# Reworked start of the mixers phase: finer pieces for the first activation and weight splits, all squares on the Scalar engine, an early activation, renumbered semaphores

A Trainium2 kernel in raw Bass, reviewed for correctness before it was run.

## The reference

~~~python
import jax, jax.numpy as jnp
from jax import lax
import numpy as np
D_MODEL = 1024
BATCH = 1
SEQ = 1024
DEPTH = 2
POOL_WIDTH = 512
POOL_WINDOWS = (2, 4, 8, 16)
POOL_GROUP = POOL_WIDTH // len(POOL_WINDOWS)
CONV_WIDTH = 512
CONV_K = 3
AB_IN = 2 * POOL_WIDTH + 4 * CONV_WIDTH
AB_MIX = POOL_WIDTH + CONV_WIDTH
MLA_HEADS = 16
QK_NOPE = 64
QK_ROPE = 32
V_HEAD = 64
Q_LORA = 768
KV_LORA = 256
QK_HEAD = QK_NOPE + QK_ROPE
MLA_WIDTH = MLA_HEADS * V_HEAD
C_IN = Q_LORA + KV_LORA + QK_ROPE + MLA_WIDTH
ROPE_THETA = 10000.0
Q_BLOCK = 128
EPS = 1e-6
N_EVEN = (DEPTH + 1) // 2
N_ODD = DEPTH // 2
kernel_name = "hybrid_pool_shortconv_mla_trunk"
def rms_norm(x, g):
    xf = x.astype(jnp.float32)
    y = xf * lax.rsqrt(jnp.mean(xf * xf, axis=-1, keepdims=True) + EPS)
    return (y * g.astype(jnp.float32)).astype(x.dtype)
def pool_mixer(u, w, scale):
    B, S, _ = u.shape
    uf = u.astype(jnp.float32)
    cs = jnp.cumsum(uf, axis=1)
    t = jnp.arange(1, S + 1, dtype=jnp.float32)[None, :, None]
    diffs = []
    for g, win in enumerate(POOL_WINDOWS):
        sl = slice(g * POOL_GROUP, (g + 1) * POOL_GROUP)
        csg = cs[..., sl]
        lag = jnp.pad(csg, ((0, 0), (win, 0), (0, 0)))[:, :S]
        mean = (csg - lag) / jnp.minimum(t, float(win))
        diffs.append(mean - uf[..., sl])
    d = jnp.stack(diffs, axis=2).astype(u.dtype)
    y = jnp.einsum('bsgc,gcd->bsgd', d, w).reshape(B, S, POOL_WIDTH)
    return y * scale
def short_conv_mixer(h, b_gate, c_gate, w):
    S = h.shape[1]
    u = c_gate * h
    up = jnp.pad(u, ((0, 0), (CONV_K - 1, 0), (0, 0)))
    conv = w[0] * up[:, 0:S]
    for k in range(1, CONV_K):
        conv = conv + w[k] * up[:, k:k + S]
    return b_gate * conv
def even_layer(x, norm_g, w_in, pool_w, pool_scale, conv_w, w_out):
    h = rms_norm(x, norm_g)
    proj = h @ w_in
    u_a, z_a, h_b, b_b, c_b, z_b = jnp.split(
        proj, [POOL_WIDTH, 2 * POOL_WIDTH, 2 * POOL_WIDTH + CONV_WIDTH,
               2 * POOL_WIDTH + 2 * CONV_WIDTH, 2 * POOL_WIDTH + 3 * CONV_WIDTH], axis=-1)
    y_a = pool_mixer(u_a, pool_w, pool_scale) * jax.nn.silu(z_a)
    y_b = short_conv_mixer(h_b, b_b, c_b, conv_w) * jax.nn.silu(z_b)
    return x + jnp.concatenate([y_a, y_b], axis=-1) @ w_out
def rope_tail(q, cos, sin):
    q_n, q_r = q[..., :QK_NOPE], q[..., QK_NOPE:]
    half = QK_ROPE // 2
    x1, x2 = q_r[..., :half], q_r[..., half:]
    c, s = cos[:, :, None, :], sin[:, :, None, :]
    rot = jnp.concatenate([x1 * c - x2 * s, x1 * s + x2 * c], axis=-1)
    return jnp.concatenate([q_n, rot.astype(q.dtype)], axis=-1)
def causal_attention(q, k, v):
    B, S, H, _ = q.shape
    n_blocks = S // Q_BLOCK
    k_idx = jnp.arange(S)
    scale = QK_HEAD ** -0.5
    def block(i):
        start = i * Q_BLOCK
        qb = lax.dynamic_slice_in_dim(q, start, Q_BLOCK, axis=1)
        s = jnp.einsum('bqhd,bkhd->bhqk', qb, k,
                       preferred_element_type=jnp.float32) * scale
        q_idx = start + jnp.arange(Q_BLOCK)
        s = jnp.where(k_idx[None, :] <= q_idx[:, None], s, -jnp.inf)
        p = jax.nn.softmax(s, axis=-1)
        return jnp.einsum('bhqk,bkhd->bqhd', p.astype(v.dtype), v)
    o = lax.map(block, jnp.arange(n_blocks))
    return o.transpose(1, 0, 2, 3, 4).reshape(B, S, H * V_HEAD)
def odd_layer(x, cos, sin, norm_g, w_in, q_lat_g, w_uq, kv_lat_g, w_ukv,
              q_head_g, k_head_g, w_out):
    B, S, _ = x.shape
    h = rms_norm(x, norm_g)
    c_q, c_kv, k_rope, z = jnp.split(
        h @ w_in, [Q_LORA, Q_LORA + KV_LORA, Q_LORA + KV_LORA + QK_ROPE], axis=-1)
    q = (rms_norm(c_q, q_lat_g) @ w_uq).reshape(B, S, MLA_HEADS, QK_HEAD)
    kv = (rms_norm(c_kv, kv_lat_g) @ w_ukv).reshape(B, S, MLA_HEADS, QK_NOPE + V_HEAD)
    k_nope, v = kv[..., :QK_NOPE], kv[..., QK_NOPE:]
    k = jnp.concatenate(
        [k_nope, jnp.broadcast_to(k_rope[:, :, None, :], (B, S, MLA_HEADS, QK_ROPE))], axis=-1)
    q = rope_tail(rms_norm(q, q_head_g), cos, sin)
    k = rope_tail(rms_norm(k, k_head_g), cos, sin)
    o = causal_attention(q, k, v)
    return x + (o * jax.nn.silu(z)) @ w_out
def setup_inputs(seed: int = 0) -> dict:
    key = jax.random.key(seed)
    ks = jax.random.split(key, 17)
    nrm = jax.random.normal
    f32 = jnp.float32
    x = nrm(ks[0], (BATCH, SEQ, D_MODEL), f32)
    offset = jax.random.randint(ks[1], (BATCH, 1), 0, 1024, dtype=jnp.int32)
    positions = (offset + jnp.arange(SEQ, dtype=jnp.int32)[None, :]).astype(jnp.int32)
    return {
        "x": x,
        "positions": positions,
        "norm_ab": 1.0 + 0.02 * nrm(ks[2], (N_EVEN, D_MODEL), f32),
        "w_in_ab": nrm(ks[3], (N_EVEN, D_MODEL, AB_IN), f32) * D_MODEL ** -0.5,
        "pool_w": nrm(ks[4], (N_EVEN, len(POOL_WINDOWS), POOL_GROUP, POOL_GROUP), f32) * POOL_GROUP ** -0.5,
        "pool_scale": 1.0 + 0.1 * nrm(ks[5], (N_EVEN, POOL_WIDTH), f32),
        "conv_w": nrm(ks[6], (N_EVEN, CONV_K, CONV_WIDTH), f32) * CONV_K ** -0.5,
        "w_out_ab": nrm(ks[7], (N_EVEN, AB_MIX, D_MODEL), f32) * AB_MIX ** -0.5,
        "norm_c": 1.0 + 0.02 * nrm(ks[8], (N_ODD, D_MODEL), f32),
        "w_in_c": nrm(ks[9], (N_ODD, D_MODEL, C_IN), f32) * D_MODEL ** -0.5,
        "q_lat_norm": 1.0 + 0.02 * nrm(ks[10], (N_ODD, Q_LORA), f32),
        "w_uq": nrm(ks[11], (N_ODD, Q_LORA, MLA_HEADS * QK_HEAD), f32) * Q_LORA ** -0.5,
        "kv_lat_norm": 1.0 + 0.02 * nrm(ks[12], (N_ODD, KV_LORA), f32),
        "w_ukv": nrm(ks[13], (N_ODD, KV_LORA, MLA_HEADS * (QK_NOPE + V_HEAD)), f32) * KV_LORA ** -0.5,
        "q_head_norm": 1.0 + 0.02 * nrm(ks[14], (N_ODD, QK_HEAD), f32),
        "k_head_norm": 1.0 + 0.02 * nrm(ks[15], (N_ODD, QK_HEAD), f32),
        "w_out_c": nrm(ks[16], (N_ODD, MLA_WIDTH, D_MODEL), f32) * MLA_WIDTH ** -0.5,
    }
def reference(x, positions, norm_ab, w_in_ab, pool_w, pool_scale, conv_w, w_out_ab,
              norm_c, w_in_c, q_lat_norm, w_uq, kv_lat_norm, w_ukv, q_head_norm,
              k_head_norm, w_out_c):
    inv_freq = ROPE_THETA ** (-jnp.arange(0, QK_ROPE, 2, dtype=jnp.float32) / QK_ROPE)
    ang = positions.astype(jnp.float32)[..., None] * inv_freq
    cos, sin = jnp.cos(ang), jnp.sin(ang)
    for layer in range(DEPTH):
        i = layer // 2
        if layer % 2 == 0:
            x = even_layer(x, norm_ab[i], w_in_ab[i], pool_w[i], pool_scale[i],
                           conv_w[i], w_out_ab[i])
        else:
            x = odd_layer(x, cos, sin, norm_c[i], w_in_c[i], q_lat_norm[i], w_uq[i],
                          kv_lat_norm[i], w_ukv[i], q_head_norm[i], k_head_norm[i],
                          w_out_c[i])
    return x
_drawn_inputs = setup_inputs
def setup_inputs(seed=0):
    import zlib
    import numpy as np
    out = dict(_drawn_inputs(seed))
    spreads = {}
    factors = {'norm_ab': 3.122,
     'norm_c': 8.0,
     'q_lat_norm': 8.0,
     'kv_lat_norm': 8.0,
     'q_head_norm': 8.0,
     'k_head_norm': 8.0}
    for name, (base, spread) in spreads.items():
        noise = np.random.default_rng([zlib.crc32(name.encode()), seed]).standard_normal(out[name].shape)
        drawn = base * np.exp(spread * noise) if base else spread * noise
        out[name] = __import__('jax').numpy.asarray(drawn.astype(out[name].dtype))
    for name, factor in factors.items():
        out[name] = (out[name] * factor).astype(out[name].dtype)
    return out
~~~

## The kernel before

This version passed the check below.

Parts that the change does not touch are left out, as marked.

~~~python
from contextlib import ExitStack
import concourse.bass as bass
import numpy as np
from concourse import mybir
F32 = mybir.dt.float32
F32R = mybir.dt.float32r
I32 = mybir.dt.int32
F16 = mybir.dt.float16
ACT = mybir.ActivationFunctionType
ALU = mybir.AluOpType
AX_X = mybir.AxisListType.X
P = 128
BANK = 512
S = 1024
D = 1024
NT = S // P
NK = D // P
WINDOWS = (2, 4, 8, 16)
GROUPS = len(WINDOWS)
MIX = 512
AB_IN = 6 * MIX
CONV_K = 3
HEADS, NOPE, ROPE, VH = 16, 64, 32, 64
QKH = NOPE + ROPE
HALF = ROPE // 2
Q_LORA, KV_LORA = 768, 256
KQ, KKV = Q_LORA // P, KV_LORA // P
Q_COLS = HEADS * QKH
KV_COLS = HEADS * (NOPE + VH)
Z_COL = Q_LORA + KV_LORA + ROPE
C_IN = Z_COL + HEADS * VH
THETA = 10000.0
EPS = 1e-6
SCALE = float(QKH) ** -0.5
MASKED = -1e30
PAIRS = HEADS // 2
ORDER = (7, 3, 6, 2, 5, 1, 4, 0)
BLK = 2 * P
UP = 2.0 ** 12
TINY = 1e-30
HPG = 4
VGROUPS = HEADS // HPG
V_TOP = 2.0 ** 14
KVG, QG = HPG * (NOPE + VH), HPG * QKH
GROUP_W = KKV * KVG + KQ * QG
# ... lines 46 to 56 left out
RSQRT_STEPS = 10
def rsqrt(nc, link, y, t, x):
    link(nc.vector.tensor_scalar(y.bitcast(I32), x.bitcast(I32), -0.5, float(0x5F3759DF), ALU.mult, ALU.add))
    for _ in range(3):
        link(nc.vector.tensor_tensor(t, y, y, ALU.mult))
        link(nc.vector.scalar_tensor_tensor(t, t, -0.5, x, ALU.mult, ALU.mult))
        link(nc.vector.scalar_tensor_tensor(y, t, 1.5, y, ALU.add, ALU.mult))
def three_passes(nc, out, w_hi, w_lo, a_hi, a_lo, first, last):
    nc.tensor.matmul(out, w_hi, a_hi, start=first, stop=False)
    nc.tensor.matmul(out, w_hi, a_lo, start=False, stop=False)
    return nc.tensor.matmul(out, w_lo, a_hi, start=False, stop=last)
def phase(nc, name):
    ctx = ExitStack()
    def sb(n, shape, dt=F32):
        return ctx.enter_context(nc.sbuf_tensor(f"{name}_{n}", shape, dt))
    def ps(n, shape):
        return ctx.enter_context(nc.psum_tensor(f"{name}_{n}", shape, F32))
    def sem(n):
        return ctx.enter_context(nc.semaphore(f"{name}_{n}"))
    return ctx, sb, ps, sem
def mixers(nc, x_t, gamma, w_in, pool_w, pool_scale, conv_w, ident, mask, act_hi, act_lo, y, w_out, w_next, w_next_in,
           early_w, early_hi, early_lo):
    ctx, sb, ps, sem = phase(nc, "mix")
    with ctx:
        FIRST = 3
# ... lines 82 to 102 left out
        count = sb("count", [P, max(WINDOWS)])
        inv = sb("inv", [P, max(WINDOWS)])
        head = sb("head", [P, max(WINDOWS)])
        gam = sb("gam", [P, NK])
        ms = sb("ms", [P, NT])
        rstd = sb("rstd", [P, NT])
        tmp = sb("tmp", [P, NT])
        x_sb = y
        proj = ps("proj", [P, FIRST, S])
        pooled = ps("pooled", [P, S])
        w_loaded = [sem(f"w_loaded{n}") for n in range(FIRST)]
        early_loaded = [sem(f"early_loaded{n}") for n in range(FIRST)]
        filled, shaped, gamma_in = sem("filled"), sem("shaped"), sem("gamma_in")
        x_in = [sem(f"x_in{k}") for k in range(NK)]
        x_high, x_done = sem("x_high"), sem("x_done")
        act_squared, pool_squared, added = sem("act_squared"), sem("pool_squared"), sem("added")
        summed, spread_ready, spread, rstd_set = sem("summed"), sem("spread_ready"), sem("spread"), sem("rstd_set")
        small = [sem(f"small{n}") for n in range(3)]
        hi_done, lo_done, proj_ready, evacuated = sem("hi_done"), sem("lo_done"), sem("proj_ready"), sem("evacuated")
        silued = sem("silued")
        counted, d_ready, pool_ready, mixed = sem("counted"), sem("d_ready"), sem("pool_ready"), sem("mixed")
        chain, pw_high, pw_done = sem("chain"), sem("pw_high"), sem("pw_done")
        N = 6 * GROUPS
        dest = [u, za, hb, bb, cb, zb]
        w_rows = w_in.rearrange("(k p) n -> p k n", p=P)
        ACT_SQ = NK // 2
        def weight(m, which):
            early = 3 <= m < 6
            tile = ((early_w, early_hi, early_lo) if early else (w, w_hi, w_lo))[which]
            return tile[:, m % FIRST]
        def square_of(k):
            return dest[k % 6]
        with nc.Block() as block:
            @block.sync
            def _(sp):
                def load_x(k):
                    sp.dma_start(x_sb[:, k, :], x_t[k * P:(k + 1) * P, :]).then_inc(x_in[k], 16)
                def load(m, j, col):
                    sp.wait_ge(proj_ready, m + 1)
                    sp.dma_start(w[:, j % FIRST], w_rows[:, :, col]).then_inc(w_loaded[j % FIRST], 16)
                def first(j):
                    sp.dma_start(weight(j, 0), w_rows[:, :, j * MIX:j * MIX + P]).then_inc(
                        w_loaded[j] if j < FIRST else early_loaded[j - FIRST], 16)
                load_x(0)
                first(0)
                first(1)
# ... lines 149 to 155 left out
                    for j in range(6):
                        load(6 * g + j, j, bass.ds(sp.snap(g * P + j * MIX), P))
                for k in range(NK):
                    sp.dma_start(w_next[:, k, :], w_out[k * P:(k + 1) * P, :]).then_inc(w_next_in, 16)
            @block.gpsimd
            def _(pool):
                nc.gpsimd.memset(ones[:], 1.0).then_inc(filled, 1)
                pool.wait_ge(filled, 3)
                nc.gpsimd.affine_select(out=ident[:], in_=ident[:], compare_op=ALU.not_equal, fill=1.0,
                                        base=0, pattern=[[-1, P]], channel_multiplier=1).then_inc(shaped, 1)
                tri = mask[:, S - P:S]
                nc.gpsimd.affine_select(out=tri, in_=tri, compare_op=ALU.is_ge, fill=MASKED,
                                        base=0, pattern=[[-1, P]], channel_multiplier=1)
                nc.gpsimd.iota(count[:], pattern=[[1, max(WINDOWS)]], base=1, channel_multiplier=0,
                               allow_small_or_imprecise_dtypes=True).then_inc(counted, 1)
                for k in range(ACT_SQ, NK):
                    pool.wait_ge(x_in[k], 16)
                    if k >= 6:
                        pool.wait_ge(added, k - 5)
                    nc.gpsimd.tensor_tensor(square_of(k)[:], x_sb[:, k, :], x_sb[:, k, :], ALU.mult).then_inc(pool_squared, 1)
            @block.scalar
            def _(act):
                with nc.allow_non_contiguous_dma(reason="a few scalars per channel"):
                    act.dma_start(gam[:], gamma.rearrange("(k p) -> p k", p=P)).then_inc(gamma_in, 16)
                act.sem_inc(proj_ready, FIRST)
                def high(m):
                    if m < FIRST:
                        act.wait_ge(w_loaded[m], 16)
                    elif m < 6:
                        act.wait_ge(early_loaded[m - FIRST], 16)
                    else:
                        act.wait_ge(w_loaded[m % FIRST], 16 * (m // FIRST))
                        act.wait_ge(proj_ready, m + 1)
                    nc.scalar.activation(weight(m, 1), weight(m, 0), ACT.Copy).then_inc(hi_done, 1)
                def x_split(k):
                    act.wait_ge(x_in[k], 16)
                    if k == 0:
                        act.wait_ge(gamma_in, 16)
                    nc.scalar.activation(act_hi[:, k, :], x_sb[:, k, :], ACT.Copy, scale=gam[:, k:k + 1]).then_inc(x_high, 1)
                def square(k):
                    nc.scalar.activation(square_of(k)[:], x_sb[:, k, :], ACT.Square).then_inc(act_squared, 1)
                for k in range(NK):
                    x_split(k)
                    if k < FIRST:
                        high(k)
                    if 1 <= k <= ACT_SQ:
                        square(k - 1)
                high(FIRST)
                act.dma_start(pw[:], pool_w.rearrange("g c d -> c g d")).then_inc(small[0], 16)
                with nc.allow_non_contiguous_dma(reason="a few scalars per channel"):
                    act.dma_start(scl[:], pool_scale.rearrange("(g p) -> p g", p=P)).then_inc(small[1], 16)
                    act.dma_start(cw[:], conv_w.rearrange("k (g p) -> p k g", p=P)).then_inc(small[2], 16)
                act.wait_ge(spread, 1)
                nc.scalar.activation(rstd_all[:], pooled[:], ACT.Copy).then_inc(rstd_set, 1)
                act.wait_ge(small[0], 16)
                for m in range(N):
                    if m % 6 == 0:
                        if m:
                            act.wait_ge(pw_done, m // 6)
                            act.wait_ge(pool_ready, m // 6)
                        nc.scalar.activation(pw_hi[:], pw[:, m // 6], ACT.Copy).then_inc(pw_high, 1)
                    if FIRST - 1 <= m < N - 2:
                        high(m + 2)
                    if m % 6 in (1, 5):
                        act.wait_ge(evacuated, m + 1)
                        nc.scalar.activation(dest[m % 6][:], dest[m % 6][:], ACT.Silu).then_inc(silued, 1)
            @block.vector
            def _(dve):
                nc.vector.memset(ident[:], 0.0).then_inc(filled, 1)
                nc.vector.memset(mask[:], 0.0).then_inc(filled, 1)
                link = Chain(dve, chain)
                def low(m):
                    dve.wait_ge(hi_done, m + 1)
                    nc.vector.tensor_tensor(weight(m, 2), weight(m, 0), f32(weight(m, 1)),
                                            ALU.subtract).then_inc(lo_done, 1)
                def x_low(k):
                    dve.wait_ge(x_high, k + 1)
                    nc.vector.scalar_tensor_tensor(act_lo[:, k, :], x_sb[:, k, :], gam[:, k:k + 1], f32(act_hi[:, k, :]),
                                                   ALU.mult, ALU.subtract).then_inc(x_done, 1)
                def add_square(k):
                    total = sums[:, 0]
                    if k < ACT_SQ:
                        dve.wait_ge(act_squared, k + 1)
                    else:
                        dve.wait_ge(pool_squared, k - ACT_SQ + 1)
                    if k > 1:
                        dve.wait_ge(added, k - 1)
                    nc.vector.tensor_tensor(total, square_of(0)[:] if k == 1 else total, square_of(k)[:],
                                            ALU.add).then_inc(added, 1)
                dve.wait_ge(gamma_in, 16)
                for k in range(NK):
                    x_low(k)
                    if k < FIRST:
                        low(k)
                    if k >= 2:
                        add_square(k - 1)
                add_square(NK - 1)
                low(FIRST)
                dve.wait_ge(summed, 1)
                link(nc.vector.tensor_scalar(ms[:], pooled[:, :NT], 1.0 / D, EPS, ALU.mult, ALU.add))
                rsqrt(nc, link, rstd[:], tmp[:], ms[:])
                diagonal = sums[:, 1].rearrange("p (t c) -> p t c", t=NT)
                dve.wait_ge(shaped, 1)
                nc.vector.tensor_tensor(diagonal, ident[:].unsqueeze(1).to_broadcast([P, NT, P]),
                                        rstd[:].unsqueeze(2).to_broadcast([P, NT, P]), ALU.mult).then_inc(spread_ready, 1)
                dve.wait_ge(counted, 1)
                dve.wait_ge(small[1], 16)
                dve.wait_ge(small[2], 16)
                dve.wait_ge(rstd_set, 1)
                def pool_sums(g, m):
                    win = WINDOWS[g]
                    src, n = u, 0
# ... lines 268 to 282 left out
                    link(nc.vector.tensor_copy(d_hi[:], other))
                    nc.vector.tensor_tensor(d_lo[:], other, f32(d_hi[:]), ALU.subtract).then_inc(d_ready, 1)
                def conv(g):
                    ch, acc = sums[:, 0], sums[:, 1]
# ... lines 287 to 294 left out
                for m in range(N):
                    if FIRST <= m < N - 1 and m % 6 != 2:
                        low(m + 1)
                    g = m // 6
                    dve.wait_ge(proj_ready, m + FIRST + 1)
                    nc.vector.tensor_tensor(dest[m % 6][:], proj[:, m % FIRST], rstd_all[:], ALU.mult).then_inc(evacuated, 1)
                    if m % 6 == 1:
                        dve.wait_ge(evacuated, m + 1)
                        dve.wait_ge(pw_high, g + 1)
                        nc.vector.tensor_tensor(pw_lo[:], pw[:, g], f32(pw_hi[:]), ALU.subtract).then_inc(pw_done, 1)
                        pool_sums(g, m + 2)
                    if m % 6 == 4:
# ... lines 307 to 309 left out
                        dve.wait_ge(silued, 2 * g + 1)
                        nc.vector.scalar_tensor_tensor(y[:, g, :], pooled[:], scl[:, g:g + 1], za[:],
                                                       ALU.mult, ALU.mult).then_inc(mixed, 1)
                    if m % 6 == 5:
                        dve.wait_ge(silued, 2 * g + 2)
                        nc.vector.tensor_tensor(y[:, GROUPS + g, :], sums[:, 1], zb[:], ALU.mult)
            @block.tensor
            def _(pe):
                def project(m, k, c):
                    cols = slice(c * BANK, (c + 1) * BANK)
                    return three_passes(nc, proj[:, m % FIRST, cols], weight(m, 1)[:, k], weight(m, 2)[:, k],
                                        act_hi[:, k, cols], act_lo[:, k, cols], k == 0, k == NK - 1)
                def project_group(g, j0):
                    for j in range(j0, 6):
                        m = 6 * g + j
                        pe.wait_ge(lo_done, m + 1)
                        pe.wait_ge(evacuated, m - FIRST + 1)
                        for c in range(2):
                            for k in range(NK):
                                last = project(j if isinstance(g, int) else 6 + j, k, c)
                        last.then_inc(proj_ready, 1)
                        if j == 4:
                            pool_map(g)
                def pool_map(g):
                    pe.wait_ge(pw_done, g + 1)
                    pe.wait_ge(d_ready, g + 1)
                    if not isinstance(g, int):
                        pe.wait_ge(mixed, g)
                    for c in range(2):
                        cols = slice(c * BANK, (c + 1) * BANK)
                        last = three_passes(nc, pooled[:, cols], pw_hi[:], pw_lo[:],
                                            d_hi[:, cols], d_lo[:, cols], True, True)
                    last.then_inc(pool_ready, 1)
                def token_sums():
                    pe.wait_ge(added, NK - 1)
                    for t in range(NT):
                        last = nc.tensor.matmul(pooled[:, t:t + 1], sums[:, 0, t * P:(t + 1) * P], ones[:, 0:1],
                                                start=True, stop=True)
                    last.then_inc(summed, 1)
                def spread_rstd():
                    pe.wait_ge(spread_ready, 1)
                    for c in range(2):
                        cols = slice(c * BANK, (c + 1) * BANK)
                        last = nc.tensor.matmul(pooled[:, cols], ones[:], sums[:, 1, cols], start=True, stop=True)
                    last.then_inc(spread, 1)
                for k in range(NK):
                    pe.wait_ge(x_done, k + 1)
                    for j in range(FIRST):
                        if k == 0:
                            pe.wait_ge(lo_done, j + 1)
                        for c in range(2):
                            last = project(j, k, c)
                        if k == NK - 1:
                            last.then_inc(proj_ready, 1)
                    if k == NK - 4:
                        token_sums()
                    if k == NK - 2:
                        spread_rstd()
                project_group(0, FIRST)
                with pe.Fori(1, GROUPS) as g:
                    project_group(g, 0)
class Weights:
    def __init__(self, nc, keep, name):
        self.nc = nc
        self.w = keep.enter_context(nc.sbuf_tensor(f"{name}_w", [P, 2, NK, P], F32))
        self.w_hi = keep.enter_context(nc.sbuf_tensor(f"{name}_w_hi", [P, 2, NK, P], F32R))
        self.w_lo = keep.enter_context(nc.sbuf_tensor(f"{name}_w_lo", [P, 2, NK, P], F32R))
        self.w_loaded = [keep.enter_context(nc.semaphore(f"{name}_w_loaded{n}")) for n in range(2)]
        self.hi_done = keep.enter_context(nc.semaphore(f"{name}_hi_done"))
        self.lo_done = keep.enter_context(nc.semaphore(f"{name}_lo_done"))
    def load(self, sp, w_in, m, slot, col):
        sp.wait_ge(self.lo_done, m + 1)
        sp.dma_start(self.w[:, slot], w_in.rearrange("(k p) n -> p k n", p=P)[:, :, col]).then_inc(
            self.w_loaded[slot], 16)
    def high(self, act, m, proj_ready=None):
        act.wait_ge(self.w_loaded[m % 2], 16 * (m // 2 + 1))
        if proj_ready is not None:
            act.wait_ge(proj_ready, m + 1)
        self.nc.scalar.activation(self.w_hi[:, m % 2], self.w[:, m % 2], ACT.Copy).then_inc(self.hi_done, 1)
    def low(self, dve, m):
        dve.wait_ge(self.hi_done, m + 1)
        self.nc.vector.tensor_tensor(self.w_lo[:, m % 2], self.w[:, m % 2], f32(self.w_hi[:, m % 2]),
                                     ALU.subtract).then_inc(self.lo_done, 1)
def output_projection(nc, name, features, res_dram, dest, w, w_hi, w_lo, w_in, norm=None, following=None):
    ctx, sb, ps, sem = phase(nc, name)
    with ctx:
        a_hi = sb("a_hi", [P, 2, NK, P], F32R)
        a_lo = sb("a_lo", [P, 2, NK, P], F32R)
        SLOTS = 3
# ... lines 399 to 417 left out
        with nc.Block() as block:
            @block.sync
            def _(sp):
# ... lines 421 to 428 left out
                for t in range(NT):
                    n = t % SLOTS
                    sp.wait_ge(added, t + 3)
                    sp.dma_start(dest[t * P:(t + 1) * P, :], res[:, n, :]).then_inc(stored[n], 16)
                    if t and t - 1 + SLOTS < NT:
# ... lines 434 to 441 left out
            def _(act):
                if norm:
                    act.dma_start(gam[:], gamma.to_broadcast([P, D])).then_inc(gamma_in, 16)
                def split_features(t, ks=slice(0, NK)):
                    if t >= 2:
                        act.wait_ge(projected, t - 1)
                    nc.scalar.activation(a_hi[:, t % 2, ks], features[:, ks, t * P:(t + 1) * P],
                                         ACT.Copy).then_inc(a_high, 1)
                split_features(0, slice(0, NK // 2))
                for k in range(NK):
                    if k == 1:
                        split_features(0, slice(NK // 2, NK))
                    act.wait_ge(w_in, 16 * NK)
                    nc.scalar.activation(w_hi[:, k, :], w[:, k, :], ACT.Copy).then_inc(w_high, 1)
                split_features(1)
                for t in range(NT):
                    if norm:
                        act.wait_ge(added, t + 3)
                        if t:
                            act.wait_ge(squared, t)
                        nc.scalar.activation(squares[:], res[:, t % SLOTS, :], ACT.Square,
                                             accum_out=ss[:, t:t + 1]).then_inc(squared, 1)
                    if t + 2 < NT:
                        split_features(t + 2)
                    if norm:
                        act.wait_ge(turned, t + 1)
                        nc.scalar.activation(act_hi[:, :, t * P:(t + 1) * P], tp[:], ACT.Copy).then_inc(act_high, 1)
                    if following and t in (2, 3):
                        following[1].high(act, t - 2)
            @block.vector
            def _(dve):
# ... lines 473 to 475 left out
                def low_features(t, half=1):
                    ks = slice(0, NK) if t else slice(half * NK // 2, (half + 1) * NK // 2)
                    dve.wait_ge(a_high, t + half + 1)
                    nc.vector.tensor_tensor(a_lo[:, t % 2, ks], features[:, ks, t * P:(t + 1) * P],
                                            f32(a_hi[:, t % 2, ks]), ALU.subtract).then_inc(a_done, 1)
                low_features(0, 0)
                for k in range(NK):
# ... lines 483 to 485 left out
                    nc.vector.tensor_tensor(w_lo[:, k, :], w[:, k, :], f32(w_hi[:, k, :]),
                                            ALU.subtract).then_inc(w_done, 1)
                low_features(1)
                if norm:
                    link = Chain(dve, scalars)
                    dve.wait_ge(gamma_in, 16)
                for t in range(NT):
                    n = t % SLOTS
                    dve.wait_ge(res_in[n], 16 * (t // SLOTS + 1))
                    dve.wait_ge(projected, t + 1)
                    nc.vector.tensor_tensor(res[:, n, :], out[:, t % 2, :], res[:, n, :], ALU.add).then_inc(added, 1)
                    if norm:
                        one = slice(t, t + 1)
                        dve.wait_ge(squared, t + 1)
                        link(nc.vector.tensor_scalar(ms[:, one], ss[:, one], 1.0 / D, EPS, ALU.mult, ALU.add))
                        rsqrt(nc, link, rstd[:, one], tmp[:, one], ms[:, one])
# ... lines 502 to 505 left out
                    if norm:
                        dve.wait_ge(act_high, t + 1)
                        cols = slice(t * P, (t + 1) * P)
                        nc.vector.tensor_tensor(act_lo[:, :, cols], tp[:], f32(act_hi[:, :, cols]),
                                                ALU.subtract).then_inc(act_done, 1)
                    if following and t in (2, 3):
                        following[1].low(dve, t - 2)
            @block.tensor
            def _(pe):
# ... lines 515 to 521 left out
                for t in range(NT):
                    pe.wait_ge(a_done, t + 2 if t else 1)
                    pe.wait_ge(added, t + 1)
                    for k in range(NK):
                        if t == 0 and k == NK // 2:
# ... lines 527 to 536 left out
                if following:
                    early, ps_next = following[1], following[2]
                    pe.wait_ge(act_done, NT // 2)
                    for m in range(2):
                        pe.wait_ge(early.lo_done, m + 3)
                        pe.wait_ge(added, NT + 1 + m)
                        for k in range(NK):
                            if m and k == 3:
# ... lines 545 to 547 left out
def latent_projection(nc, w_in, positions, q_lat_g, kv_lat_g, q_head_g, k_head_g, ident, act_hi, act_lo,
# ... lines 549 to 551 left out
    with ctx:
# ... lines 553 to 590 left out
        LAT = KQ + KKV
        N = LAT + 1 + NK
        TOP_AT, SPREAD_AT = 2 * NT + P, 2 * NT + 2 * P
        with nc.Block() as block:
# ... lines 595 to 607 left out
            @block.gpsimd
            def _(pool):
                for j in range(HALF):
                    f = float(np.float32(THETA ** (-2.0 * j / ROPE)))
                    nc.gpsimd.memset(freq[:, j:j + 1], f).then_inc(freq_set, 1)
                nc.gpsimd.memset(ones[:], 1.0).then_inc(ones_set, 1)
                nc.gpsimd.memset(ones_row[:], 1.0).then_inc(ones_set, 1)
                for n, m in enumerate([1, 2, 3, 4, 5, 7]):
                    if n:
                        pool.wait_ge(summed, n)
                    pool.wait_ge(squared, m + 1)
                    total = sq[:, 0 if m < KQ else 1, :]
                    nc.gpsimd.tensor_tensor(total, total, squares[:], ALU.add).then_inc(summed, 1)
            @block.scalar
            def _(act):
                act.sem_inc(evacuated, 2)
                with nc.allow_non_contiguous_dma(reason="a few scalars per channel or token"):
                    act.dma_start(gam[:, :KQ], q_lat_g.rearrange("(k p) -> p k", p=P)).then_inc(gam_in[0], 16)
                    act.dma_start(gam[:, KQ:], kv_lat_g.rearrange("(k p) -> p k", p=P)).then_inc(gam_in[1], 16)
                    act.dma_start(pos_i[:], positions.rearrange("(t p) -> p t", p=P)).then_inc(small_in[0], 16)
                act.dma_start(head_g[:, 0], q_head_g.to_broadcast([P, QKH])).then_inc(small_in[1], 16)
# ... lines 629 to 631 left out
                for m in range(N):
# ... lines 633 to 642 left out
                    if m < LAT:
# ... lines 644 to 646 left out
                        else:
                            sq_dst = squares[:]
                            before = m - 1 if m < KQ else m - 2
                            if before:
                                act.wait_ge(summed, before)
                        nc.scalar.activation(sq_dst, src, ACT.Square).then_inc(squared, 1)
                        act.wait_ge(squared, m + 1)
                        act.sem_inc(evacuated, 1)
                        if m == 2:
                            act.wait_ge(reduced, 2)
                            nc.scalar.activation(trig[:], red[:], ACT.Sin).then_inc(trig_done, 1)
                    elif m == LAT:
                        nc.scalar.activation(krt[0:ROPE, :], src[0:ROPE, :], ACT.Copy).then_inc(evacuated, 1)
                    else:
                        nc.scalar.activation(gate[:, m - LAT - 1, :], src, ACT.Silu).then_inc(evacuated, 1)
# ... lines 662 to 741 left out
            def _(pe):
                def tile(m, slot, chunks=range(2)):
                    pe.wait_ge(lo_done, m + 3)
                    pe.wait_ge(evacuated, m + 1)
                    for c in chunks:
# ... lines 747 to 781 left out
TURN = float(np.float32(1.0 / (2.0 * np.pi)))
ROUND = float(1.5 * 2 ** 23)
PI = float(np.nextafter(np.float32(np.pi), np.float32(0)))
# ... lines 785 to 791 left out
TWO_PI = _two_pi_parts()
def heads_and_attention(nc, w_ukv, w_uq, w_raw, w_place, w_in, latent, lat_lo, rms_qkv, rms_v, q_tab, k_rope, k_rope_ss,
                        gain, qk_d, v_d, score_scale, v_unscale, ident, mask, gate, w_out, w_next, w_next_in):
    ctx, sb, ps, sem = phase(nc, "heads")
    with ctx:
        G = HEADS // HPG
        UNITS = G * NT
        XSLOTS, VSLOTS, LAG = 8, 4, 2
        LATE, LATE_LOW = UNITS - 4, UNITS - 5
        AHEAD, BEHIND, TURN_LAG, PIECES = 2, 2, 5, 6
# ... lines 802 to 837 left out
        HALF_T = 2 * S * 2
# ... lines 839 to 872 left out
        QUAD = 4
# ... lines 874 to 882 left out
        NCH = len(chunks)
# ... lines 884 to 908 left out
        N = HEADS * NT
# ... lines 910 to 913 left out
        PER_HEAD = sum(len(pieces(i)) for i in range(NT))
# ... lines 915 to 950 left out
        with nc.Block() as block:
# ... lines 952 to 1015 left out
            def _(act):
                def weight_high(g, chunk):
# ... lines 1018 to 1021 left out
                    nc.scalar.activation(weight(kv_hi, uq_hi, g, chunk), weight(kv_raw, uq_raw, g, chunk),
                                         ACT.Copy).then_inc(w_high, 1)
                def kv_split(c):
                    nc.scalar.activation(kv_features(lat_hi, c), kv_features(latent, c), ACT.Copy).then_inc(akv_high, 1)
                def q_split(t):
                    nc.scalar.activation(q_features(lat_hi, t), q_features(latent, t), ACT.Copy).then_inc(aq_high, 1)
                def head_split(w):
                    act.wait_ge(turned, w + 1)
                    if w >= 2:
                        act.wait_ge(y_stored[w % 2], 16 * (w // 2))
                    else:
                        act.wait_ge(cleared, 1)
                    nc.scalar.activation(y[:, w % 2, :, :, :QKH], x[:, w % XSLOTS], ACT.Copy).then_inc(y_high, 1)
                def exponentials(n):
                    h, i = tile_of(n)
                    row = probs(n, 0, (i + 1) * P)
                    act.wait_ge(s_free, n + 1)
                    nc.scalar.activation(row, row, ACT.Exp, bias=neg_max[:, h % 2, i:i + 1], scale=-1.0,
                                         accum_out=total[:, h % 2, i:i + 1]).then_inc(exp_done, 1)
                def high(n, k):
                    width = len(pieces(tile_of(n)[1])[k]) * P
                    q = piece_no(n, k)
# ... lines 1044 to 1046 left out
                    nc.scalar.activation(pt_hi[:, q % PIECES, :width], t_ps[:, banks[("piece", n, k)] % 3, :width],
                                         ACT.Copy).then_inc(pt_high, 1)
                def copy_out(g):
                    act.wait_ge(pv_done, piece_no(4 * g + 3, len(pieces(ORDER[(4 * g + 3) % NT])) - 1) + 1)
                    if g >= 2:
                        act.wait_ge(o_summed, g - 1)
                    nc.scalar.activation(o_raw[:, g % 2], o_ps[:, g % 2], ACT.Copy,
                                         scale=v_unscale[:, g // (2 * HPG):g // (2 * HPG) + 1]).then_inc(o_copied, 1)
                kv_split(0)
                for chunk in kv_chunks:
# ... lines 1057 to 1060 left out
                for u in range(UNITS):
# ... lines 1062 to 1069 left out
                    nc.scalar.activation(v[:, u % VSLOTS], kv_view(u)[:, :, NOPE:], ACT.Copy,
                                         scale=rms_v[:, g, t:t + 1]).then_inc(v_done, 1)
                    if u >= XSLOTS:
                        act.wait_ge(y_low, u - XSLOTS + 1)
# ... lines 1074 to 1076 left out
                    nc.scalar.activation(k_squares(u), kv_view(u)[:, :, :NOPE], ACT.Square,
                                         scale=rms_kv).then_inc(kv_squared, 1)
                    if g == 0 and t + 1 < NT:
                        if t == 1:
# ... lines 1081 to 1083 left out
                    nc.scalar.activation(x[:, u % XSLOTS, 0], q_view(u), ACT.Copy, scale=rms_q)
                    nc.scalar.activation(q_squares(u), q_view(u), ACT.Square, scale=rms_q).then_inc(q_squared, 1)
                    if g + 1 < G:
                        for chunk in when.get(t, ()):
# ... lines 1088 to 1102 left out
            def _(dve):
                link = Chain(dve, chain)
                def weight_low(g, chunk):
                    dve.wait_ge(w_high, NCH * g + chunks.index(chunk) + 1)
                    nc.vector.tensor_tensor(weight(kv_lo, uq_lo, g, chunk), weight(kv_raw, uq_raw, g, chunk),
                                            f32(weight(kv_hi, uq_hi, g, chunk)), ALU.subtract).then_inc(w_done, 1)
                def kv_split(c):
                    dve.wait_ge(akv_high, c + 1)
                    nc.vector.tensor_tensor(kv_features(lat_lo, c), kv_features(latent, c),
                                            f32(kv_features(lat_hi, c)), ALU.subtract).then_inc(akv_done, 1)
                def q_split(t):
                    dve.wait_ge(aq_high, t + 1)
                    nc.vector.tensor_tensor(q_features(lat_lo, t), q_features(latent, t),
                                            f32(q_features(lat_hi, t)), ALU.subtract).then_inc(aq_done, 1)
                def root(b):
                    t0 = b * QUAD % NT
# ... lines 1119 to 1125 left out
                    dve.sem_inc(rooted, 1)
                def scale(w):
                    q, k = x[:, w % XSLOTS, 0], x[:, w % XSLOTS, 1, :, :NOPE]
                    nc.vector.tensor_tensor(q, q, roots(w, 0).to_broadcast([P, HPG, QKH]), ALU.mult)
                    nc.vector.tensor_tensor(k, k, roots(w, 1).to_broadcast([P, HPG, NOPE]), ALU.mult).then_inc(scaled, 1)
                def head_split(w):
                    dve.wait_ge(y_high, w + 1)
                    nc.vector.tensor_tensor(y[:, w % 2, :, :, P:P + QKH], x[:, w % XSLOTS], y[:, w % 2, :, :, :QKH],
                                            ALU.subtract).then_inc(y_low, 1)
                def maxima(n):
                    h, i = tile_of(n)
# ... lines 1137 to 1140 left out
                    nc.vector.tensor_tensor_reduce(probs(n, 0, width), scores(i, 0, width), mask[:, S - width:],
                                                   score_scale[:], 3e38, ALU.add, ALU.min,
                                                   neg_max[:, h % 2, i:i + 1]).then_inc(s_free, 1)
                def low(n, k):
                    width = len(pieces(tile_of(n)[1])[k]) * P
                    q = piece_no(n, k)
                    dve.wait_ge(pt_high, q + 1)
                    nc.vector.tensor_tensor(pt_lo[:, q % PIECES, :width], t_ps[:, banks[("piece", n, k)] % 3, :width],
                                            pt_hi[:, q % PIECES, :width], ALU.subtract).then_inc(pt_low, 1)
                def inverse(g):
                    h = g // 2
# ... lines 1152 to 1364 left out
def hybrid_trunk(nc, x, x_t, positions, norm_ab, w_in_ab, pool_w, pool_scale, conv_w, w_out_ab, norm_c, w_in_c,
                 q_lat_norm, w_uq, kv_lat_norm, w_ukv, q_head_norm, k_head_norm, w_out_c, out):
    x1_d = nc.dram_tensor("x1_scratch", [S, D], F32, kind="Internal").ap()
    qk_d = nc.dram_tensor("qk_scratch", [S, 2, HEADS * BLK], F16, kind="Internal").ap()
    v_d = nc.dram_tensor("v_scratch", [S, HEADS * VH], F32, kind="Internal").ap()
    with ExitStack() as keep:
        def sb(n, shape, dt=F32, ctx=keep):
            return ctx.enter_context(nc.sbuf_tensor(n, shape, dt))
# ... lines 1373 to 1382 left out
        BIG = NK * S * 4
        base = -(-nc.sbuf_base // 32) * 32
        sb("arena01", [P, 2, NK, S])
        w_out0_in = keep.enter_context(nc.semaphore("w_out0_in"))
        w_out1_in = keep.enter_context(nc.semaphore("w_out1_in"))
        def big(n, name, dt=F32):
            return nc.alloc_sbuf_tensor_at(name, [P, NK, S], dt, offset=base + n * BIG)
        w_kv_in = keep.enter_context(nc.semaphore("w_kv_in"))
        with ExitStack() as layers:
# ... lines 1392 to 1400 left out
            lat_ps = layers.enter_context(nc.psum_tensor("lat_proj", [P, 2, S], F32))
# ... lines 1402 to 1415 left out
        with nc.sbuf_tensor("w_out1_hi", [P, NK, D], F32R) as w_hi:
            output_projection(nc, "out1", gate, x1_d, out[0], w_out1, w_hi, big(1, "w_out1_lo", F32R), w_out1_in)
INPUTS = ["x", "x_t", "positions", "norm_ab", "w_in_ab", "pool_w", "pool_scale", "conv_w", "w_out_ab", "norm_c",
          "w_in_c", "q_lat_norm", "w_uq", "kv_lat_norm", "w_ukv", "q_head_norm", "k_head_norm", "w_out_c"]
def kernel(**inputs):
# ... lines 1421 to 1424 left out
    for name in INPUTS:
        a = np.ascontiguousarray(inputs["x"][0].T if name == "x_t" else inputs[name])
        arrays[f"in_{name}"] = a
        args.append(nc.dram_tensor(f"in_{name}", a.shape, mybir.dt.from_np(a.dtype), kind="ExternalInput").ap())
    out = nc.dram_tensor("out_x", (1, S, D), F32, kind="ExternalOutput").ap()
# ... lines 1430 to 1433 left out
~~~

## The change

The change aims to start the first matmuls of the mixers phase sooner. The first feature tile is split in two column halves, and each of the first three weight tiles is split into its first k-slice and the rest, so TensorE can begin on small pieces. The squares for the RMS norm that GpSimd computed (k = 4 to 7) move to ScalarE, and the semaphore counts are renumbered to match. A tiny Copy on ScalarE at the start is meant to bring up the activation path while the loads are still in flight.

~~~diff
--- before.py
+++ after.py
@@ -114,9 +114,9 @@
         early_loaded = [sem(f"early_loaded{n}") for n in range(FIRST)]
         filled, shaped, gamma_in = sem("filled"), sem("shaped"), sem("gamma_in")
         x_in = [sem(f"x_in{k}") for k in range(NK)]
         x_high, x_done = sem("x_high"), sem("x_done")
-        act_squared, pool_squared, added = sem("act_squared"), sem("pool_squared"), sem("added")
+        squared, added, warmed = sem("squared"), sem("added"), sem("warmed")
         summed, spread_ready, spread, rstd_set = sem("summed"), sem("spread_ready"), sem("spread"), sem("rstd_set")
         small = [sem(f"small{n}") for n in range(3)]
         hi_done, lo_done, proj_ready, evacuated = sem("hi_done"), sem("lo_done"), sem("proj_ready"), sem("evacuated")
         silued = sem("silued")
@@ -124,13 +124,14 @@
         chain, pw_high, pw_done = sem("chain"), sem("pw_high"), sem("pw_done")
         N = 6 * GROUPS
         dest = [u, za, hb, bb, cb, zb]
         w_rows = w_in.rearrange("(k p) n -> p k n", p=P)
-        ACT_SQ = NK // 2
         def weight(m, which):
             early = 3 <= m < 6
             tile = ((early_w, early_hi, early_lo) if early else (w, w_hi, w_lo))[which]
             return tile[:, m % FIRST]
+        halves = [slice(0, BANK), slice(BANK, S)]
+        first_k, later_k = slice(0, 1), slice(1, NK)
         def square_of(k):
             return dest[k % 6]
         with nc.Block() as block:
             @block.sync
@@ -167,40 +168,48 @@
                 nc.gpsimd.affine_select(out=tri, in_=tri, compare_op=ALU.is_ge, fill=MASKED,
                                         base=0, pattern=[[-1, P]], channel_multiplier=1)
                 nc.gpsimd.iota(count[:], pattern=[[1, max(WINDOWS)]], base=1, channel_multiplier=0,
                                allow_small_or_imprecise_dtypes=True).then_inc(counted, 1)
-                for k in range(ACT_SQ, NK):
-                    pool.wait_ge(x_in[k], 16)
-                    if k >= 6:
-                        pool.wait_ge(added, k - 5)
-                    nc.gpsimd.tensor_tensor(square_of(k)[:], x_sb[:, k, :], x_sb[:, k, :], ALU.mult).then_inc(pool_squared, 1)
             @block.scalar
             def _(act):
                 with nc.allow_non_contiguous_dma(reason="a few scalars per channel"):
                     act.dma_start(gam[:], gamma.rearrange("(k p) -> p k", p=P)).then_inc(gamma_in, 16)
                 act.sem_inc(proj_ready, FIRST)
+                act.wait_ge(filled, 2)
+                nc.scalar.activation(tmp[:], mask[:, :NT], ACT.Copy).then_inc(warmed, 1)
+                def first_high(j, ks):
+                    act.wait_ge(w_loaded[j], 16)
+                    nc.scalar.activation(w_hi[:, j, ks], w[:, j, ks], ACT.Copy).then_inc(hi_done, 1)
                 def high(m):
-                    if m < FIRST:
-                        act.wait_ge(w_loaded[m], 16)
-                    elif m < 6:
+                    if m < 6:
                         act.wait_ge(early_loaded[m - FIRST], 16)
                     else:
                         act.wait_ge(w_loaded[m % FIRST], 16 * (m // FIRST))
                         act.wait_ge(proj_ready, m + 1)
                     nc.scalar.activation(weight(m, 1), weight(m, 0), ACT.Copy).then_inc(hi_done, 1)
-                def x_split(k):
+                def x_split(k, cols=slice(0, S)):
                     act.wait_ge(x_in[k], 16)
-                    if k == 0:
-                        act.wait_ge(gamma_in, 16)
-                    nc.scalar.activation(act_hi[:, k, :], x_sb[:, k, :], ACT.Copy, scale=gam[:, k:k + 1]).then_inc(x_high, 1)
+                    nc.scalar.activation(act_hi[:, k, cols], x_sb[:, k, cols], ACT.Copy, scale=gam[:, k:k + 1]).then_inc(x_high, 1)
                 def square(k):
-                    nc.scalar.activation(square_of(k)[:], x_sb[:, k, :], ACT.Square).then_inc(act_squared, 1)
-                for k in range(NK):
+                    if k >= 6:
+                        act.wait_ge(added, k - 5)
+                    nc.scalar.activation(square_of(k)[:], x_sb[:, k, :], ACT.Square).then_inc(squared, 1)
+                act.wait_ge(gamma_in, 16)
+                x_split(0, halves[0])
+                first_high(0, first_k)
+                x_split(0, halves[1])
+                first_high(1, first_k)
+                first_high(2, first_k)
+                x_split(1)
+                for j in range(FIRST):
+                    first_high(j, later_k)
+                    square(j)
+                    if j < 2:
+                        x_split(j + 2)
+                for k in range(4, NK):
                     x_split(k)
-                    if k < FIRST:
-                        high(k)
-                    if 1 <= k <= ACT_SQ:
-                        square(k - 1)
+                    square(k - 1)
+                square(NK - 1)
                 high(FIRST)
                 act.dma_start(pw[:], pool_w.rearrange("g c d -> c g d")).then_inc(small[0], 16)
                 with nc.allow_non_contiguous_dma(reason="a few scalars per channel"):
                     act.dma_start(scl[:], pool_scale.rearrange("(g p) -> p g", p=P)).then_inc(small[1], 16)
@@ -224,33 +233,41 @@
                 nc.vector.memset(ident[:], 0.0).then_inc(filled, 1)
                 nc.vector.memset(mask[:], 0.0).then_inc(filled, 1)
                 link = Chain(dve, chain)
                 def low(m):
-                    dve.wait_ge(hi_done, m + 1)
+                    dve.wait_ge(hi_done, m + FIRST + 1)
                     nc.vector.tensor_tensor(weight(m, 2), weight(m, 0), f32(weight(m, 1)),
                                             ALU.subtract).then_inc(lo_done, 1)
-                def x_low(k):
-                    dve.wait_ge(x_high, k + 1)
-                    nc.vector.scalar_tensor_tensor(act_lo[:, k, :], x_sb[:, k, :], gam[:, k:k + 1], f32(act_hi[:, k, :]),
-                                                   ALU.mult, ALU.subtract).then_inc(x_done, 1)
+                def first_low(j, ks, done):
+                    dve.wait_ge(hi_done, done)
+                    nc.vector.tensor_tensor(w_lo[:, j, ks], w[:, j, ks], f32(w_hi[:, j, ks]), ALU.subtract).then_inc(lo_done, 1)
+                def x_low(k, done, cols=slice(0, S)):
+                    dve.wait_ge(x_high, done)
+                    nc.vector.scalar_tensor_tensor(act_lo[:, k, cols], x_sb[:, k, cols], gam[:, k:k + 1],
+                                                   f32(act_hi[:, k, cols]), ALU.mult, ALU.subtract).then_inc(x_done, 1)
                 def add_square(k):
                     total = sums[:, 0]
-                    if k < ACT_SQ:
-                        dve.wait_ge(act_squared, k + 1)
-                    else:
-                        dve.wait_ge(pool_squared, k - ACT_SQ + 1)
+                    dve.wait_ge(squared, k + 1)
                     if k > 1:
                         dve.wait_ge(added, k - 1)
                     nc.vector.tensor_tensor(total, square_of(0)[:] if k == 1 else total, square_of(k)[:],
                                             ALU.add).then_inc(added, 1)
                 dve.wait_ge(gamma_in, 16)
-                for k in range(NK):
-                    x_low(k)
-                    if k < FIRST:
-                        low(k)
-                    if k >= 2:
-                        add_square(k - 1)
-                add_square(NK - 1)
+                x_low(0, 1, halves[0])
+                first_low(0, first_k, 1)
+                x_low(0, 2, halves[1])
+                first_low(1, first_k, 2)
+                first_low(2, first_k, 3)
+                x_low(1, 3)
+                for j in range(FIRST):
+                    first_low(j, later_k, j + 4)
+                    if j < 2:
+                        x_low(j + 2, j + 4)
+                for k in range(4, NK):
+                    x_low(k, k + 2)
+                    add_square(k - 3)
+                for k in range(5, NK):
+                    add_square(k)
                 low(FIRST)
                 dve.wait_ge(summed, 1)
                 link(nc.vector.tensor_scalar(ms[:], pooled[:, :NT], 1.0 / D, EPS, ALU.mult, ALU.add))
                 rsqrt(nc, link, rstd[:], tmp[:], ms[:])
@@ -321,9 +338,9 @@
                                         act_hi[:, k, cols], act_lo[:, k, cols], k == 0, k == NK - 1)
                 def project_group(g, j0):
                     for j in range(j0, 6):
                         m = 6 * g + j
-                        pe.wait_ge(lo_done, m + 1)
+                        pe.wait_ge(lo_done, m + FIRST + 1)
                         pe.wait_ge(evacuated, m - FIRST + 1)
                         for c in range(2):
                             for k in range(NK):
                                 last = project(j if isinstance(g, int) else 6 + j, k, c)
@@ -352,17 +369,18 @@
                         cols = slice(c * BANK, (c + 1) * BANK)
                         last = nc.tensor.matmul(pooled[:, cols], ones[:], sums[:, 1, cols], start=True, stop=True)
                     last.then_inc(spread, 1)
                 for k in range(NK):
-                    pe.wait_ge(x_done, k + 1)
                     for j in range(FIRST):
-                        if k == 0:
-                            pe.wait_ge(lo_done, j + 1)
+                        if k < 2:
+                            pe.wait_ge(lo_done, FIRST * k + j + 1)
                         for c in range(2):
+                            if j == 0:
+                                pe.wait_ge(x_done, c + 1 if k == 0 else k + 2)
                             last = project(j, k, c)
                         if k == NK - 1:
                             last.then_inc(proj_ready, 1)
-                    if k == NK - 4:
+                    if k == NK - 3:
                         token_sums()
                     if k == NK - 2:
                         spread_rstd()
                 project_group(0, FIRST)
~~~

## The check

The check is the build for the chip, then a run in the instruction-level simulator with its race detector on. The run must end, and the outputs must be finite and agree with the reference within bounds. The ways it can end:

A. it passes
B. a data race: two accesses to the same memory (SBUF, PSUM or DRAM) that nothing orders, a PSUM bank conflict among them
C. a semaphore race: a wait that different increments can meet, or an increment or clear that is not ordered with a wait and can change what the wait sees
D. deadlock or hang: instructions wait on each other for ever, whether the build finds the cycle, the simulator stops, or the run times out
E. NaN or inf turns up in an output or on the way
F. wrong values: finite, but they differ from the reference by more than the check allows
G. a read of memory that was never written or still holds another tile's data, or an access out of bounds
H. the build refuses the kernel: no space, an operand or instruction that the hardware rules do not allow, or a check of the builder such as low-precision accumulation
I. the chip stops the program with an error

## The review, before the run

**Least trusted: the early activation.** ScalarE now runs `act.wait_ge(filled, 2)` and then `nc.scalar.activation(tmp[:], mask[:, :NT], ACT.Copy)`.

`filled` receives three increments from two engines:
- GpSimd's `memset(ones[:], 1.0)`.
- VectorE's `memset(ident[:], 0.0)`.
- VectorE's `memset(mask[:], 0.0)`.

Nothing orders the GpSimd increment against the two VectorE increments. The value 2 can therefore be `ident` plus `mask`, or `ones` plus `ident`. Only the first set proves that `mask` has been written.

The second set is also the likely one. `ones` and `ident` are about 128 elements wide, while `mask` is about 1024 and comes second on VectorE. The only earlier user of this semaphore, `pool.wait_ge(filled, 3)`, takes the total and so has no ambiguity.

The values do no harm. `tmp` is scratch that `rsqrt` writes before reading, and nothing waits on `warmed`. The wait is still ambiguous, and the read of `mask[:, 0:8]` is unordered against its memset. If the read really comes first, it sees unwritten bytes. The later `affine_select` on `mask[:, S - P:S]` touches columns 896 to 1023 and does not overlap.

**hi_done.** The first slices give 1, 2, 3 and the later slices 4, 5, 6. `high(3)` gives 7. `first_low` waits for 1, 2, 3 and then `j + 4`; `low(m)` waits for `m + FIRST + 1`, which is 7 for m = 3. These match.

**lo_done.** TensorE waits for `FIRST * k + j + 1`: 1 to 3 at k = 0, and 4 to 6 at k = 1. Later groups wait for `m + FIRST + 1`. VectorE issues in that order. Safe.

**x_high and x_done.** The two halves give 1 and 2, tile 1 gives 3, tiles 2 and 3 give 4 and 5, and tiles 4 to 7 give 6 to 9. `x_low` waits for exactly these. TensorE waits for `c + 1` at k = 0 and `k + 2` afterwards. Safe.

**squared and added.** ScalarE alone increments `squared`, eight times in order of k. `add_square(k)` waits for `k + 1`. `added` ends at 7, which is what `token_sums` needs.

**Reuse of the square buffers.** `square(6)` overwrites `u` after `added >= 1`, and `square(7)` overwrites `za` after `added >= 2`. `add_square(1)` is the first-round reader of both buffers, so the reuse is ordered. The later evacuations into `dest` follow all the additions on VectorE.

**Deadlock.** `add_square(1)` follows `x_low(4)`. ScalarE reaches `x_split(7)` before it blocks in `square(6)`, so VectorE can always advance. TensorE waits for all seven additions at k = 5, and none of them needs TensorE. The `summed`, `spread_ready`, `spread` chain stays acyclic, with `spread_rstd` at k = 6.

**Weights and x_sb.** A reload of `w` still waits for `proj_ready`, which follows all the splits. `x_sb` aliases `y`. VectorE writes `y` only after it has waited for all eight squares, so the last ScalarE reads are ordered.

**tmp.** ScalarE's write is early. VectorE's `rsqrt` comes after waits on later ScalarE instructions, so the write-write pair is ordered.

**PSUM and shapes.** The projection order within each bank is still k = 0 to 7, with start at k = 0 and stop at k = 7. `token_sums` and `spread_rstd` use `pooled`, in other banks. The slices `[:, j, ks]` agree in shape among `w`, `w_hi` and `w_lo`.

**Numerics.** The hi/lo split is elementwise, so splitting it by column or by k changes nothing. Squares from ScalarE in place of GpSimd are a negligible difference.

The semaphore ambiguity and the unordered `mask` read come from the same line, so the open question is which is reported first. The wait comes before the access and can be met by different increments, which favours the semaphore report. If the detector judges only memory accesses, the `mask` read is a data race.

Chances: A 11%, B 33%, C 46%, D 2%, E 2%, F 1%, G 3%, H 1%, I 1%.

Forecast: C.

## The result

The version failed with a semaphore race.

~~~text
SemaphoreRace: Activation (I-159) waits for semaphore $109 mix_filled >= 2, which can be met by Pool (I-145) (incremented it to 1), DVE (I-295) (incremented it to 2) and also by DVE (I-295) (incremented it to 2), DVE (I-296) (incremented it to 3): on hardware the wait may pass after either.
~~~

## The repair

A later version passed the same check. Against the failing version:

~~~diff
--- before.py
+++ after.py
@@ -168,19 +168,19 @@
                 nc.gpsimd.affine_select(out=tri, in_=tri, compare_op=ALU.is_ge, fill=MASKED,
                                         base=0, pattern=[[-1, P]], channel_multiplier=1)
                 nc.gpsimd.iota(count[:], pattern=[[1, max(WINDOWS)]], base=1, channel_multiplier=0,
                                allow_small_or_imprecise_dtypes=True).then_inc(counted, 1)
             @block.scalar
             def _(act):
                 with nc.allow_non_contiguous_dma(reason="a few scalars per channel"):
                     act.dma_start(gam[:], gamma.rearrange("(k p) -> p k", p=P)).then_inc(gamma_in, 16)
                 act.sem_inc(proj_ready, FIRST)
-                act.wait_ge(filled, 2)
+                act.wait_ge(filled, 3)
                 nc.scalar.activation(tmp[:], mask[:, :NT], ACT.Copy).then_inc(warmed, 1)
                 def first_high(j, ks):
                     act.wait_ge(w_loaded[j], 16)
                     nc.scalar.activation(w_hi[:, j, ks], w[:, j, ks], ACT.Copy).then_inc(hi_done, 1)
                 def high(m):
                     if m < 6:
                         act.wait_ge(early_loaded[m - FIRST], 16)
                     else:
                         act.wait_ge(w_loaded[m % FIRST], 16 * (m // FIRST))
~~~

## Why

**The fault.** The new lines on ScalarE are `act.wait_ge(filled, 2)` and the activation after it, which reads `mask[:, :NT]`. Three visible instructions increment `filled` by one each. GpSimd does so with `nc.gpsimd.memset(ones[:], 1.0).then_inc(filled, 1)`. VectorE does so with `nc.vector.memset(ident[:], 0.0).then_inc(filled, 1)` and then `nc.vector.memset(mask[:], 0.0).then_inc(filled, 1)`.

VectorE's two memsets come in order, `ident` before `mask`. No wait orders GpSimd's memset against either of them. Two different pairs can therefore bring the count to 2:

- `ones` and `ident`, with `mask` still outstanding.
- `ident` and `mask`, with `ones` still outstanding.

**The message.** It lists these two pairs. The first is "Pool (I-145) (incremented it to 1), DVE (I-295) (incremented it to 2)". The second is I-295 and "DVE (I-296) (incremented it to 3)".

The printed code does not show instruction numbers. Pool has one increment of this semaphore, and the two DVE numbers are consecutive, as the two memsets are in the code. So I-145 is the `ones` memset, I-295 the `ident` memset and I-296 the `mask` memset.

The values in brackets show the order of the simulated run: Pool made the count 1, `ident` made it 2 and `mask` made it 3. In that order the threshold of 2 is reached before the memset of `mask` has signalled, although `mask` is what the activation reads. The wait is thus ambiguous, and it also fails to guarantee the data it was placed for.

The version before had one visible wait on this semaphore, `pool.wait_ge(filled, 3)`. Three is the sum of all the increments, so only the full set can meet it. The change added a second waiter with a partial threshold on a count fed by two engines.

**The repair.** The shown diff has one changed line, `act.wait_ge(filled, 2)` to `act.wait_ge(filled, 3)`, and that version passed the same check. With three increments of one each, 3 can be reached only when all three memsets have completed. There is no second set of increments left to report.

This is a cure and not a silencing. The wait now also implies that `mask` has been written, so the read of its first eight columns comes after its memset. The price is that ScalarE also waits for the `ones` memset, which the activation does not need. A semaphore of its own on the `mask` memset would be a narrower repair; if that memset then no longer increments `filled`, `pool.wait_ge(filled, 3)` must change with it, or it is never met (not run).

The rest of the change went through unaltered: the half-tile splits, the first and later weight slices, the shifted thresholds on `hi_done`, `lo_done`, `x_high` and `x_done`, and the move of the squares to ScalarE. Since the repaired version passes with all of it, none of it caused this failure.

**Not settled.** The message reports the wait and does not mention the read of `mask`. Whether the failing version would next have been stopped for a data race, or for a read of unwritten memory, is not shown.

## On a chip

The hazard is real on a chip: the Trainium skill's "Trainium Architecture — The Big Picture" says the engines run in parallel and synchronize only through semaphores, so ScalarE could copy eight columns of `mask` before they are zeroed. In the printed code the outputs would probably not suffer, because the copy lands in `tmp`, no printed line waits on `warmed`, and `rsqrt` writes `tmp` before reading it. This rests on the code and that page, not on a chip run.

## The review in hindsight

The review found the fault and chose the right letter. The deciding step was to list every increment of `filled` by engine and ask which subsets sum to the threshold: "The value 2 can therefore be `ident` plus `mask`, or `ones` plus `ident`." The tool's message names these two sets.

The contrast with `pool.wait_ge(filled, 3)`, which "takes the total and so has no ambiguity", also pointed at the repair that later passed. Its guess that the harmful pair comes first, because `mask` is the wider memset and second on VectorE, agrees with the 1, 2, 3 order in the message.

The review saw that one line gave rise to both a semaphore race and an unordered read. It chose between them on the ground that the wait precedes the access and can itself be met by different increments. That choice held, though at 46% against 33% it was not treated as certain.

Its counts for the renumbered semaphores were borne out, since the repaired version keeps all of them and passes.

## What to carry to other kernels

When a change adds a wait on an existing semaphore, list every increment of it by engine and find all the sets that reach the threshold. If unordered engines feed the count, a partial threshold may not say whether the needed producer has finished. Either wait for the total or give the needed producer a semaphore of its own. Do this for small warm-up instructions too, even when their result is thrown away.
